# Transformer-style trunk with attention, pooling, causal convolution and feed-forward layers

A Trainium2 kernel in Tile, and a series of changes to it. Each change is traced through the code, then its result is given.

The kernel runs an even layer (attention heads and windowed pooling), a feed-forward layer, an odd layer (gated causal convolution) and a second feed-forward layer on 512 tokens of width 1024. Weights arrive by DMA into the three `wr` slots of pool `wp`; ScalarE rounds them into `wh`, and VectorE or GPSIMD forms the remainder `wl`, so that `products` needs three matmuls per term into a PSUM bank. In the even layer the generator `fill()` supplies projections, pooling and early output products between the attention blocks, with the TensorE order fixed by `tc.manual_schedule`. In the odd layer `Plan` simulates engine times and slots to choose an order, which `tc.manual_schedule` then fixes on all five engines. Elsewhere Tile orders the work by dependencies and the slots of each tag, except for VectorE in the normalisation after `Plan`, whose order a further `tc.manual_schedule` fixes.

## The inputs

The reference program's inputs, by name, type and shape:

~~~text
x: float32 [1, 512, 1024]
even_norm_g: float32 [1, 1024]
even_w_in: float32 [1, 1024, 2056]
even_b_f: float32 [1, 8]
even_q_norm_g: float32 [1, 64]
even_k_norm_g: float32 [1, 64]
even_w_pool: float32 [1, 4, 128, 128]
even_pool_scale: float32 [1, 512]
even_w_out: float32 [1, 1024, 1024]
odd_norm_g: float32 [1, 1024]
odd_w_pw1: float32 [1, 1024, 2048]
odd_dw_w: float32 [1, 31, 1024]
odd_dw_b: float32 [1, 1024]
odd_ln_g: float32 [1, 1024]
odd_ln_b: float32 [1, 1024]
odd_w_pw2: float32 [1, 1024, 1024]
ffn_norm_g: float32 [2, 1024]
ffn_w_up: float32 [2, 1024, 5632]
ffn_conv_w: float32 [2, 3, 5632]
ffn_conv_b: float32 [2, 5632]
ffn_w_down: float32 [2, 2816, 1024]
~~~

## The kernel

This version passes the check below. Parts that the changes do not touch are left out, as marked.

~~~python
import itertools
import math
from contextlib import ExitStack
import concourse.bass as bass
import concourse.tile as tile
from concourse import mybir
from concourse._compat import with_exitstack
from concourse.masks import make_identity
F32 = mybir.dt.float32
F32R = mybir.dt.float32r
AF = mybir.ActivationFunctionType
ALU = mybir.AluOpType
AX = mybir.AxisListType
P = 128
T = 512
D = 1024
KT = D // P
H = 8
HD = 64
TC = T // 32
NPAIR = H // 2
QB = T // P
DFF = 2816
FT = DFF // P
CW = 31
ENGINES = {"pe": mybir.EngineType.PE, "v": mybir.EngineType.DVE, "s": mybir.EngineType.Activation,
           "g": mybir.EngineType.Pool, "sp": mybir.EngineType.SP}
WINDOWS = (2, 4, 8, 16)
PAD = 16
EPS = 1e-6
MASKED = -1e30
_COLS = (
# ... lines 33 to 40 left out
NCOL = _n
FIRST = COL["odd_g"]
class Plan:
    def __init__(self, free, slots):
        self.free, self.tasks = dict(free), []
        self.slots = {k: [min(free.values())] * n for k, n in slots.items()}
    def add(self, engine, cost, key, fn, *after, lag=0.0, take=(), give=()):
        self.tasks.append((engine, cost, key, fn, after, lag, take, give))
        return len(self.tasks) - 1
    def issue(self):
        n = len(self.tasks)
        into, left, then = [min(self.free.values())] * n, [0] * n, [[] for _ in range(n)]
        for t, task in enumerate(self.tasks):
            for d in task[4]:
                left[t] += 1
                then[d].append(t)
        ready = [t for t in range(n) if left[t] == 0]
        while ready:
            can = []
            for t in ready:
                engine, _, key, _, _, _, take, _ = self.tasks[t]
                if all(self.slots[k] for k in take):
                    at = [into[t]] + [min(self.slots[k]) for k in take]
                    can.append((key, max(at + [self.free.get(engine, at[0])]), t))
            first = min(at for _, at, _ in can)
            _, at, t = min(c for c in can if c[1] <= first + 0.15)
            engine, cost, _, fn, _, lag, take, give = self.tasks[t]
            for k in take:
                self.slots[k].remove(min(self.slots[k]))
            for k in give:
                self.slots[k].append(at + cost)
            self.free[engine] = at + cost
            ready.remove(t)
            for d in then[t]:
                left[d] -= 1
                into[d] = max(into[d], at + cost + lag)
                if left[d] == 0:
                    ready.append(d)
            if fn is not None:
                fn()
@with_exitstack
def hybrid_trunk(ctx: ExitStack, tc: tile.TileContext, x, prm, w_qk, w_v, w_f, w_u, w_pool,
                 w_out, w_pw1, w_dw, w_pw2, w_up, w_down, out):
    nc = tc.nc
    V, S, G, PE = nc.vector, nc.scalar, nc.gpsimd, nc.tensor
    cst = ctx.enter_context(tc.tile_pool(name="cst", bufs=1))
    per = ctx.enter_context(tc.tile_pool(name="per", bufs=1))
    wp = ctx.enter_context(tc.tile_pool(name="wp", bufs=3))
    ps = ctx.enter_context(tc.tile_pool(name="ps", bufs=1, space=bass.MemoryType.PSUM))
    BANKS = {"ps": 3, "s": 4, "o": 1}
    def bank(tag="ps"):
        return ps.tile([P, T], F32, tag=tag, name="bank", bufs=BANKS[tag])
    turn = itertools.cycle(["ps", "s", "ps", "s", "ps", "s", "s", "o"])
    pt = cst.tile([P, NCOL], F32, name="pt")
    res = {"x": per.tile([P, KT, T], F32, tag="x", name="xr")}
    def col(name, i=0, n=1):
        c = COL[name] + i
        return pt[:, c:c + n]
    ones_m = cst.tile([P, P], F32, name="ones_m")
    V.memset(ones_m, 1.0 / D)
    eps = cst.tile([P, 1], F32, name="eps")
    V.memset(eps, EPS)
    warm = cst.tile([P, 1], F32, name="warm")
    S.activation(out=warm, in_=eps, func=AF.Copy)
    ident = cst.tile([P, P], F32, name="ident")
    make_identity(nc, ident)
    def load_raw(src, shape):
        raw = wp.tile([P, *shape], F32, tag="wr", name="raw", bufs=3)
        nc.sync.dma_start(out=raw, in_=src)
        return raw
    def w_high(raw, shape):
        wh = wp.tile([P, *shape], F32R, tag="wh", name="wh", bufs=3)
        S.activation(out=wh, in_=raw, func=AF.Copy)
        return wh
    def w_low(raw, wh, shape, on=V):
        wl = wp.tile([P, *shape], F32R, tag="wl", name="wl", bufs=3)
        on.tensor_tensor(out=wl, in0=raw, in1=wh.bitcast(F32), op=ALU.subtract)
        return wl
    def load_parts(raw, shape, on=V):
        wh = w_high(raw, shape)
        return wh, w_low(raw, wh, shape, on)
    def load(src, shape, on=V):
        return load_parts(load_raw(src, shape), shape, on)
    def products(acc, terms, first=True, last=True):
        n = len(terms)
        for i, (ah, al, bh, bl) in enumerate(terms):
            PE.matmul(acc, lhsT=ah, rhs=bh, start=(first and i == 0), stop=False)
            PE.matmul(acc, lhsT=ah, rhs=bl, start=False, stop=False)
            PE.matmul(acc, lhsT=al, rhs=bh, start=False, stop=(last and i == n - 1))
    def split(src, h, l, g=None):
        if g is None:
            S.activation(out=h, in_=src, func=AF.Copy)
            V.tensor_tensor(out=l, in0=src, in1=h.bitcast(F32), op=ALU.subtract)
        else:
            S.activation(out=h, in_=src, func=AF.Identity, scale=g)
            V.scalar_tensor_tensor(out=l, in0=src, scalar=g, in1=h.bitcast(F32),
                                   op0=ALU.mult, op1=ALU.subtract)
    def fold(src, pool):
        t = pool.tile([P, TC, 32], F32, tag="tt", name="fold")
        V.transpose(out=t.rearrange("p a b -> p (a b)"), in_=src)
        return t[:, :, 0:1]
    def unfold(dst, src):
        V.transpose(out=dst.rearrange("p (a b) -> p a b", b=32), in_=src.to_broadcast([P, TC, 32]))
    def inv_sqrt(src, pool, n=TC):
        r = pool.tile([P, 2 * TC, 1], F32, tag="r16", name="r16", bufs=2)[:, 0:n]
        S.activation(out=r, in_=src, func=AF.Sqrt, bias=eps)
        V.reciprocal(out=r, in_=r)
        return r
    class Normed:
        def __init__(self, gname, goff, tmp):
            self.g, self.goff, self.tmp = gname, goff, tmp
            self.h = per.tile([P, KT, T], F32R, tag="xh", name="xh")
            self.l = per.tile([P, KT, T], F32R, tag="xl", name="xl")
            self.s = per.tile([P, T], F32, tag="ssum", name="ssum")
            self.r = per.tile([P, T], F32, tag="rstd", name="rstd")
        def add(self, k):
            split(res["x"][:, k], self.h[:, k], self.l[:, k], col(self.g, self.goff + k))
            if k == 0:
                S.activation(out=self.s, in_=res["x"][:, k], func=AF.Square)
            else:
                sq = self.tmp.tile([P, T], F32, tag="tt", name="sq")
                S.activation(out=sq, in_=res["x"][:, k], func=AF.Square)
                V.tensor_tensor(out=self.s, in0=self.s, in1=sq, op=ALU.add)
        def finish(self):
            ms = bank("o")
            PE.matmul(ms, lhsT=ones_m, rhs=self.s, start=True, stop=True)
            m16 = fold(ms, self.tmp)
            r16 = inv_sqrt(m16, self.tmp)
            unfold(self.r, r16)
            return m16, r16
    def residual(acc, n, nxt):
        xn = res["x"][:, n]
        V.tensor_tensor(out=xn, in0=acc, in1=xn, op=ALU.add)
        if nxt is None:
            nc.sync.dma_start(out=out[:, n], in_=xn)
        else:
            nxt.add(n)
    own = [slice(0, HD), slice(HD, P)]
    def even_layer(next_norm):
        with tc.tile_pool(name="att", bufs=1) as at, tc.tile_pool(name="att2", bufs=2) as a2, \
                tc.tile_pool(name="att4", bufs=4) as a4:
# ... lines 182 to 186 left out
            raws = [wp.tile([P, KT, P], F32, tag="wr", name="raw", bufs=3) for _ in first_w]
            parts = [(wp.tile([P, KT, P], F32R, tag="wh", name="wh", bufs=3),
                      wp.tile([P, KT, P], F32R, tag="wl", name="wl", bufs=3)) for _ in first_w]
# ... lines 190 to 200 left out
            for k in range(KT):
# ... lines 202 to 208 left out
                for acc, (wh, wl) in zip(accs0, parts):
                    products(acc, [(wh[:, k], wl[:, k], nrm.h[:, k], nrm.l[:, k])],
                             first=(k == 0), last=(k == KT - 1))
            def steps(acc, wh, wl):
                for k in range(KT):
                    products(acc, [(wh[:, k], wl[:, k], nrm.h[:, k], nrm.l[:, k])],
                             first=(k == 0), last=(k == KT - 1))
                    yield
            def project(wh, wl):
                acc = bank()
                for _ in steps(acc, wh, wl):
                    pass
                return acc
            m16, r16 = nrm.finish()
            eps_x = at.tile([P, TC, 1], F32, name="eps_x")
            V.tensor_scalar(out=eps_x, in0=m16, scalar1=EPS, scalar2=EPS * EPS - EPS,
                            op0=ALU.mult, op1=ALU.add)
            rtok = at.tile([P, QB, 1], F32, name="rtok")
# ... lines 227 to 230 left out
            at.tile([P, 40], F32, name="gap0")
            ones_h = at.tile([P, P], F32, name="ones_h")
# ... lines 233 to 235 left out
            qg8 = at.tile([P, 1], F32, name="qg8")
            V.tensor_scalar(out=qg8, in0=col("q_g"), scalar1=1.0 / math.sqrt(HD), scalar2=None,
                            op0=ALU.mult)
            at.tile([P, 56], F32, name="gap1")
            ident_r = at.tile([P, P], F32R, name="ident_r")
            V.tensor_copy(out=ident_r, in_=ident)
            msk = at.tile([P, P], F32, name="msk")
# ... lines 243 to 245 left out
            msk_r = at.tile([P, P], F32R, name="msk_r")
            V.tensor_copy(out=msk_r, in_=msk)
            oth = [own[1], own[0]]
            qB = [at.tile([P, 2, T], F32R, name=f"qB{i}") for i in range(2)]
            f = at.tile([P, T], F32, tag="k0", name="f")
            V.tensor_tensor(out=f, in0=accs0[0], in1=nrm.r, op=ALU.mult)
            e = at.tile([P, T + 64], F32, tag="u", name="e")[:, 0:T]
# ... lines 253 to 258 left out
            c = at.tile([P, T], F32, tag="mx", name="c")
            V.memset(e, 1.0)
            V.tensor_tensor_scan(out=c, data0=e, data1=f, initial=0.0, op0=ALU.mult, op1=ALU.add)
            ch = at.tile([P, T], F32R, tag="mxh", name="ch")
            cl = at.tile([P, T], F32R, tag="mxl", name="cl")
            split(c, ch, cl)
            ch, cl = ch.bitcast(F32), cl.bitcast(F32)
            def rows_of(out, i):
                t = a4.tile([P, T], F32, tag="tt", name="rows")
                V.tensor_scalar(out=t, in0=ch, scalar1=col("rows", 3 * i),
                                scalar2=col("rows", 3 * i + 2), op0=ALU.mult, op1=ALU.add)
                V.scalar_tensor_tensor(out=out, in0=cl, scalar=col("rows", 3 * i + 1), in1=t,
                                       op0=ALU.mult, op1=ALU.add)
            rows_q = a4.tile([P, T], F32, tag="tt", name="rows_q")
# ... lines 273 to 276 left out
            rows_k = at.tile([P, T], F32, tag="k0", name="rows_k")
            rows_of(rows_k, 1)
            vhl = per.tile([P, KT, T], F32R, tag="x", name="vhl")
            vh, vl = vhl[:, 0:QB], vhl[:, QB:]
            def values():
                accs = [bank(t) for t in ("s",) * 4]
                for j in range(KT // 2):
                    wh, wl = load(w_v[:, 2 * j:2 * j + 2], [2, T])
                    for t in range(QB):
                        tk = slice(t * P, (t + 1) * P)
                        products(accs[t], [(nrm.h[:, k, tk], nrm.l[:, k, tk], wh[:, k - 2 * j],
                                            wl[:, k - 2 * j]) for k in (2 * j, 2 * j + 1)],
                                 first=(j == 0), last=(j == KT // 2 - 1))
                for t in range(QB):
                    split(accs[t], vh[:, t], vl[:, t], rtok[:, t])
            mh = at.tile([P, KT, T], F32R, name="mh")
            ml = at.tile([P, KT, T], F32R, name="ml")
            def square(acc):
                sq = a4.tile([P, T], F32, tag="tt", name="sq")
                S.activation(out=sq, in_=acc, func=AF.Square)
                return sq
            def mean_square(sq):
                ms = bank("o")
                PE.matmul(ms, lhsT=ones_h, rhs=sq, start=True, stop=True)
                return fold(ms, a4)
            def qk_finish(pr, acc_k, acc_q, m_k, m_q):
                m = at.tile([P, 4, TC, 1], F32, tag="m", name="m")[:, 0:2]
                V.tensor_tensor(out=m[:, 0], in0=m_k, in1=eps_x, op=ALU.add)
                V.tensor_tensor(out=m[:, 1], in0=m_q, in1=eps_x, op=ALU.add)
                r = inv_sqrt(m.rearrange("p a b o -> p (a b) o"), a4, 2 * TC)
                nrmd = []
                for i, (acc, g) in enumerate(((acc_k, col("k_g")), (acc_q, qg8))):
                    t = a4.tile([P, T], F32, tag="tt", name="fac")
                    unfold(t, r[:, i * TC:(i + 1) * TC])
                    V.scalar_tensor_tensor(out=t, in0=acc, scalar=g, in1=t, op0=ALU.mult,
                                           op1=ALU.mult)
                    nrmd.append(t)
                    yield
                kn, qn = nrmd
                kA = a2.tile([P, 2, T], F32R, tag="kA", name="kA")
                kB = a2.tile([P, 2, T], F32R, tag="kB", name="kB")
                qA = a2.tile([P, 2, T], F32R, tag="qA", name="qA")
                for b in range(2):
                    o, p = own[b], oth[b]
                    S.activation(out=kA[o, b], in_=kn[o], func=AF.Copy)
                    S.activation(out=qA[o, b], in_=qn[o], func=AF.Copy)
                    S.activation(out=qA[p, b], in_=qn[o], func=AF.Copy)
                    V.tensor_tensor(out=kA[p, b], in0=kn[o], in1=kA[o, b].bitcast(F32),
                                    op=ALU.subtract)
                    V.tensor_tensor(out=qB[pr % 2][o, b], in0=qn[o], in1=qA[o, b].bitcast(F32),
                                    op=ALU.subtract)
                    yield
                    G.tensor_copy(out=kB[o, b], in_=kA[o, b].bitcast(F32))
                    V.tensor_scalar(out=kB[p, b], in0=rows_k[p],
                                    scalar1=col("head", 2 * pr + b)[p], scalar2=None,
                                    op0=ALU.mult)
                    yield
                ready[pr] = kA, kB, qA, qB[pr % 2]
            def pool_mix(g, acc):
                w = WINDOWS[g]
                u = at.tile([P, T + 64], F32, tag="u", name="u")[:, 0:PAD + T]
# ... lines 338 to 341 left out
                while sh < w:
                    nx = a2.tile([P, PAD + T], F32, tag="us", name="us")
# ... lines 344 to 349 left out
                mx = at.tile([P, T], F32, tag="mx", name="mx")
# ... lines 351 to 357 left out
                xh = at.tile([P, T], F32R, tag="mxh", name="mxh")
                xl = at.tile([P, T], F32R, tag="mxl", name="mxl")
# ... lines 360 to 365 left out
                split(acc, mh[:, NPAIR + g], ml[:, NPAIR + g], col("pool_scale", g))
            def out_step(job, k, first, last):
                acc, wh, wl = job
                products(acc, [(wh[:, k], wl[:, k], mh[:, k], ml[:, k])], first, last)
            ready, started, did = {}, [], []
            EARLY = [(n, k) for k in (4, 5, 0, 1, 6, 2) for n in range(2)]
            EARLY += [(2, k) for k in (4, 5, 6, 0, 1, 2, 7)]
            jobs = [("k", 2), ("q", 2), ("u", 0), ("k", 3), ("q", 3), ("u", 1), ("u", 2),
                    ("u", 3)]
            source = {"k": lambda i: w_qk[4 + i], "q": lambda i: w_qk[i], "u": lambda i: w_u[i]}
            def fill():
                def fetch(n):
                    return load(source[jobs[n][0]](jobs[n][1]), [KT, P], G)
                later = [(1, finish1)]
                acc, sq, ms = {}, {}, {}
                w = fetch(0)
                for n, (kind, i) in enumerate(jobs):
                    nxt_w = fetch(n + 1) if n + 1 < len(jobs) else None
                    acc[kind] = bank()
                    for _ in steps(acc[kind], *w):
                        yield
                        later = [(t - 1, f) for t, f in later
                                 if t > 1 or next(f, later) is not later]
                    w = nxt_w
                    if kind == "u":
                        later.append((1, pool_mix(i, acc["u"])))
                        continue
                    sq[kind] = square(acc[kind])
                    def stats(kind=kind, i=i, got=dict(acc), sq=sq[kind]):
                        ms[kind] = mean_square(sq)
                        yield
                        if kind == "q":
                            yield from qk_finish(i, got["k"], got["q"], ms["k"], ms["q"])
                    later.append((3, stats()))
                for n, k in EARLY:
                    if n == 2 and later:
                        for _, f in later:
                            for _ in f:
                                yield
                        later = []
                    if n == len(started):
                        started.append((bank(), *load(w_out[n], [KT, P], G)))
                        did.append([])
                    out_step(started[n], k, not did[n], False)
                    did[n].append(k)
                    yield
                    later = [(t - 1, f) for t, f in later
                             if t > 1 or next(f, later) is not later]
                for _, f in later:
                    for _ in f:
                        yield
            m_k, m_q = mean_square(square(accs0[1])), mean_square(square(accs0[2]))
            for _ in qk_finish(0, accs0[1], accs0[2], m_k, m_q):
                pass
            values()
            accs1 = [project(*load(source[t](1), [KT, P])) for t in "kq"]
            m_k, m_q = mean_square(square(accs1[0])), mean_square(square(accs1[1]))
            finish1 = qk_finish(1, accs1[0], accs1[1], m_k, m_q)
            def logits(pr, b, qb):
                kA, kB, qA, qb_ = ready[pr]
                n = (qb + 1) * P
                tk = slice(qb * P, n)
                s = bank("s")
                sn = s[:, 0:n]
                PE.matmul(sn, lhsT=qA[:, b, tk], rhs=kA[:, b, 0:n], start=True, stop=False)
                PE.matmul(sn, lhsT=qb_[:, b, tk], rhs=kB[:, b, 0:n], start=False, stop=False)
                PE.matmul(s[:, tk], lhsT=ident_r, rhs=msk_r, start=False, stop=True)
                nm = a4.tile([P, 1], F32, tag="nm", name="nm")
                V.tensor_reduce(out=nm, in_=sn, axis=AX.X, op=ALU.max, negate=True)
                p = a4.tile([P, T], F32, tag="p", name="p", bufs=3)
                z = a4.tile([P, 1], F32, tag="z", name="z")
                S.activation(out=p[:, 0:n], in_=sn, func=AF.Exp, bias=nm, accum_out=z)
                V.reciprocal(out=z, in_=z)
                V.tensor_scalar(out=p[:, 0:n], in0=p[:, 0:n], scalar1=z, scalar2=None,
                                op0=ALU.mult)
                return p
            def turned(p, qb, ph, pl):
                pT = bank("s")
                for j in range(qb + 1):
                    PE.transpose(pT[:, j * P:(j + 1) * P], p[:, j * P:(j + 1) * P], ident)
                at_ = slice(qb, 4 * qb + 1, 3)
                with tc.high_priority():
                    split(pT[:, 0:(qb + 1) * P].rearrange("p (j q) -> p j q", q=P), ph[:, at_],
                          pl[:, at_])
            def weighted(pr, b, ph, pl):
                acc = bank("o")
                vc = slice(pr * P, (pr + 1) * P)
                for j in range(QB):
                    blk = slice(4 * j, 3 * j + QB)
                    products(acc[:, j * P:T], [(vh[:, j, vc], vl[:, j, vc], ph[:, blk], pl[:, blk])],
                             first=(j == 0), last=(j == QB - 1))
                split(acc[own[b]], mh[own[b], pr], ml[own[b], pr])
            PACE = 2.3
# ... lines 459 to 461 left out
            with tc.manual_schedule(engines={mybir.EngineType.PE}):
                pend = [logits(*items[0]), logits(*items[1])]
                after = None
                for i, (pr, b, qb) in enumerate(items):
                    if qb == QB - 1:
                        ph = at.tile([P, 13, P], F32R, tag="ph", name="ph")
                        pl = at.tile([P, 13, P], F32R, tag="pl", name="pl")
                    ahead = items[min(i + 2, len(items) - 1)]
                    while done < PACE * (i + 1) or ahead[0] not in ready:
                        done += 1
                        if next(fl, 0) == 0:
                            break
                    if i + 2 < len(items):
                        pend.append(logits(*ahead))
                    if after is not None:
                        weighted(*after)
                        after = None
                    turned(pend.pop(0), qb, ph, pl)
                    if qb == 0:
                        after = pr, b, ph, pl
                weighted(*after)
                for _ in fl:
                    pass
            res["x"] = per.tile([P, KT, T], F32, tag="x", name="xr")
            for k in range(KT):
                nc.sync.dma_start(out=res["x"][:, k], in_=x[:, k])
            nxt = next_norm()
            for n in range(KT):
                job = started[n] if n < len(started) else (bank(next(turn)),
                                                    *load(w_out[n], [KT, P]))
                done_k = did[n] if n < len(did) else []
                order = [k for k in (4, 5, 6, 0, 1, 2, 7, 3) if k not in done_k]
                for k in order:
                    out_step(job, k, not done_k and k == order[0], k == order[-1])
                residual(job[0], n, nxt)
            nxt.finish()
            return nxt
    FOURS = (0, 2, 1, 5, 3, 4, 5, 5)
    ON_G = (14, 11, 10, 9, 8, 5, 3, 2)
    APART = (0, 1, 2, 4, 5, 6, 7)
    def odd_layer(nrm, next_norm):
        with tc.tile_pool(name="cnv", bufs=1) as cv, tc.tile_pool(name="cnv2", bufs=2) as c2, \
                tc.tile_pool(name="cnv4", bufs=4) as c4, \
                tc.tile_pool(name="cnv6", bufs=6) as c6, \
                tc.tile_pool(name="cnvd", bufs=2, space=bass.MemoryType.DRAM) as dr:
            v = cv.tile([P, KT, T], F32, name="v")
            ones_t = cv.tile([P, P], F32R, name="ones_t")
            w4 = cv.tile([P, KT * 32], F32, name="w4")
            nc.sync.dma_start(out=w4, in_=w_dw)
            eye = cv.tile([P, 2, 32], F32, name="eye")[:, 0:1]
# ... lines 512 to 514 left out
            stack = [cv.tile([P, 4, CW + T], F32, name=f"stack{i}") for i in range(2)]
            for st in stack:
                G.memset(st[:, :, 0:CW], 0.0)
            sv = cv.tile([P, T], F32, name="sv")
            sq = cv.tile([P, T], F32, name="sqs")
            mus = cv.tile([P, T], F32, name="mus")
            rs = cv.tile([P, T], F32, name="rs")
            zh = cv.tile([P, KT, T], F32R, name="zh")
            dg = cv.tile([P, sum(FOURS), 4, 32], F32, tag="zl", name="dg")
            for i in range(KT):
                m0, m1 = sum(FOURS[:i]), sum(FOURS[:i + 1])
                if m0 < m1:
                    n = 4 * FOURS[i]
                    wi = w4[:, 32 * i:32 * i + n].rearrange("p (m o) -> p m o", o=1)
                    G.tensor_tensor(out=dg[:, m0:m1].rearrange("p m g c -> p (m g) c"),
                                    in0=eye.to_broadcast([P, n, 32]),
                                    in1=wi.to_broadcast([P, n, 32]), op=ALU.mult)
            V.memset(rs[:, 0:P], -1.0 / P)
            V.tensor_copy(out=ones_t, in_=rs[:, 0:P])
            v0, v0h, v0l = mus, zh[:, KT - 2], zh[:, KT - 1]
            plan = Plan({"pe": 0.0, "v": -4.0, "s": -4.0, "g": -4.0, "sp": -12.0},
                        {"raw": 3, "wh": 3, "wl": 3, "ps": 3, "s": 4, "o": 1, "a": 2, "tt": 2,
                         "u": 4, "d": 2, "stack0": 1, "stack1": 1, "y2": 2, "tap": 6})
            add = plan.add
            r_known = add(None, 0.0, 0.0, None, lag=5.0)
            squares = {}
            def conv(i, pivot, sums):
                mine = {}
                s0, s1 = 4 * FOURS[i], 4 * FOURS[i] + ON_G[i]
                y = v[:, i]
                def wcol(s):
                    return col("dw_w", i * CW + CW - 1 - s)
                def shifted(s):
                    return mine["u"][:, CW - s:CW - s + T]
                def gemm(j):
                    tag = ("ps", "ps", "ps", "o")[(2 * i + j) % 4]
                    def raw():
                        mine["raw", j] = load_raw(w_pw1[2 * i + j], [KT, P])
                    def high():
                        mine["wh", j] = w_high(mine["raw", j], [KT, P])
                    def low():
                        mine["wl", j] = w_low(mine["raw", j], mine["wh", j], [KT, P])
                    def mm():
                        mine["acc", j] = bank(tag)
                        wh, wl = mine["wh", j], mine["wl", j]
                        products(mine["acc", j], [(wh[:, k], wl[:, k], nrm.h[:, k], nrm.l[:, k])
                                                  for k in range(KT)])
                    key = i + 0.4 * j
                    t = add("sp", 1.4, key - 9.0, raw, lag=2.2, take=["raw"])
                    t = add("s", 0.95, key - 9.0, high, t, take=["wh"])
                    t = add("v", 1.14, key - 9.0, low, t, take=["wl"], give=["raw"])
                    return add("pe", 5.2, key - 6.2, mm, t, take=[tag], give=["wh", "wl"]), tag
                def times_r(j):
                    mine["g", j] = c2.tile([P, T], F32, tag=("a", "tt")[j], name="ab")
                    V.tensor_tensor(out=mine["g", j], in0=mine["acc", j], in1=nrm.r, op=ALU.mult)
                def sigmoid():
                    S.activation(out=mine["g", 1], in_=mine["g", 1], func=AF.Sigmoid)
                def zeros():
                    mine["u"] = c4.tile([P, CW + T], F32, tag="u", name="u")
                    G.memset(mine["u"][:, 0:CW], 0.0)
                def gated():
                    V.tensor_tensor(out=mine["u"][:, CW:], in0=mine["g", 0], in1=mine["g", 1],
                                    op=ALU.mult)
                (t0, tag0), (t1, tag1) = gemm(0), gemm(1)
                key = i - 2.8
                z = add("g", 0.06, key, zeros, take=["u"])
                t0 = add("v", 0.6, key, lambda: times_r(0), t0, r_known, take=["a"], give=[tag0])
                t1 = add("v", 0.6, key, lambda: times_r(1), t1, r_known, take=["tt"], give=[tag1])
                t1 = add("s", 0.55, key, sigmoid, t1)
                u = add("v", 0.6, key, gated, t0, t1, z, give=["a", "tt"])
                def spill():
                    mine["d"] = dr.tile([P, 3 + T], F32, tag="d", name="d")
                    nc.sync.dma_start(out=mine["d"], in_=mine["u"][:, CW - 3:])
                def fetch(n):
                    nc.sync.dma_start(out=stack[i % 2][fourth[n], :, CW:],
                                      in_=mine["d"][:, 3 - n:3 - n + T].rearrange(
                                          "(g c) t -> c g t", c=32))
                def mean(n):
                    if n == 0:
                        mine["c"] = bank("s")
                    PE.matmul(mine["c"], lhsT=ones_t, rhs=(v0h, v0l)[n], start=(n == 0), stop=False)
                def four(m):
                    for g in range(4):
                        PE.matmul(mine["c"][fourth[g]], lhsT=dg[:, sum(FOURS[:i]) + m, g],
                                  rhs=stack[i % 2][:, g, CW - 4 * m:CW - 4 * m + T],
                                  start=False, stop=(m == FOURS[i] - 1))
                used, parts = [], []
                if i > 0:
                    st = f"stack{i % 2}"
                    t = add("sp", 0.8, -9.0, spill, u, lag=2.2, take=["d"])
                    t = add(None, 0.0, 0.0, None, t, take=[st])
                    used = [add("sp", 0.4, -9.0, lambda n=n: fetch(n), t, lag=2.6)
                            for n in range(4)]
                    add(None, 0.0, 0.0, None, *used, give=["d"])
                    t = add("pe", 0.22, i - 2.0, lambda: mean(0), pivot[0], take=["s"])
                    t = add("pe", 0.22, i - 2.0, lambda: mean(1), pivot[1], t)
                    for m in range(FOURS[i]):
                        t = add("pe", 0.94, i - 2.0, lambda m=m: four(m), t, *used,
                                give=[st] * (m == FOURS[i] - 1))
                    parts.append(t)
                def begin_g():
                    mine["y2"] = c2.tile([P, T], F32, tag="y2", name="y2")
                    S.activation(out=mine["y2"], in_=shifted(s0), func=AF.Identity,
                                 scale=wcol(s0), bias=col("dw_b", i))
                def tap_s(s):
                    mine[s] = c6.tile([P, T], F32, tag="tap", name="tap")
                    S.activation(out=mine[s], in_=shifted(s), func=AF.Identity, scale=wcol(s))
                def tap_g(s):
                    G.tensor_tensor(out=mine["y2"], in0=mine["y2"], in1=mine[s], op=ALU.add)
                g = b = add("s", 0.6, i + 2.8, begin_g, u, take=["y2"])
                for s in range(s0 + 1, s1):
                    t = add("s", 0.61, i + 2.8, lambda s=s: tap_s(s), b, take=["tap"])
                    g = add("g", 1.23, i + 2.8, lambda s=s: tap_g(s), g, t, lag=0.1, give=["tap"])
                used.append(g)
                def begin_v(s):
                    mine["e"] = bank("s")
                    V.tensor_scalar(out=mine["e"], in0=shifted(s), scalar1=wcol(s), scalar2=None,
                                    op0=ALU.mult)
                def tap_v(s):
                    acc = mine["e" if i in APART else "c"]
                    V.scalar_tensor_tensor(out=acc, in0=shifted(s), scalar=wcol(s), in1=acc,
                                           op0=ALU.mult, op1=ALU.add)
                for s in range(s1, CW):
                    key = i + 1.3 + (2 * s >= s1 + CW)
                    if s == s1 and i in APART:
                        t = add("v", 0.67, key, lambda s=s: begin_v(s), u, lag=0.13, take=["s"])
                    else:
                        t = add("v", 0.67, key, lambda s=s: tap_v(s), u,
                                parts[0] if s == s1 else t, lag=0.13)
                used.append(t)
                add(None, 0.0, 0.0, None, *used, give=["u"])
                def total(out, acc, y2):
                    V.tensor_tensor(out=out, in0=mine[acc], in1=y2, op=ALU.add)
                def square():
                    squares[i] = c2.tile([P, T], F32, tag="a", name="sq")
                    S.activation(out=squares[i], in_=y, func=AF.Square)
                if i > 0:
                    key = i + 2.4
                    if i in APART:
                        g = add("v", 0.6, key, lambda: total(mine["y2"], "e", mine["y2"]), g, t,
                                give=["s"])
                        parts.append(g)
                    else:
                        parts += [g, t]
                    t = add("v", 0.6, key, lambda: total(y, "c", mine["y2"]), *parts,
                            give=["s", "y2"])
                    q = add("s", 0.55, key, square, t, take=["a"])
                    if i < KT - 1:
                        sums[0] = add("g", 1.23, i + 8.5, lambda: G.tensor_tensor(
                            out=sv, in0=sv, in1=y, op=ALU.add), t, sums[0])
                        sums[1] = add("g", 1.23, i + 8.5, lambda: G.tensor_tensor(
                            out=sq, in0=sq, in1=squares[i], op=ALU.add), q, sums[1], give=["a"])
                    return pivot, sums
                def high():
                    S.activation(out=v0h, in_=v0, func=AF.Copy)
                def low():
                    V.tensor_tensor(out=v0l, in0=v0, in1=v0h.bitcast(F32), op=ALU.subtract)
                def first_mean():
                    mine["c"] = bank("s")
                    PE.matmul(mine["c"], lhsT=ones_t, rhs=v0h, start=True, stop=False)
                    PE.matmul(mine["c"], lhsT=ones_t, rhs=v0l, start=False, stop=True)
                t = add("v", 0.6, -9.0, lambda: total(v0, "e", mine["y2"]), g, t,
                        give=["s", "y2"])
                h = add("s", 0.55, -9.0, high, t)
                l = add("v", 0.6, -9.0, low, h)
                t = add("pe", 0.43, -9.0, first_mean, l, take=["s"])
                t = add("v", 0.6, -9.0, lambda: total(y, "c", v0), t, give=["s"])
                return (h, l), [
                    add("g", 1.83, 5.0, lambda: G.tensor_copy(out=sv, in_=y), t),
                    add("s", 0.55, 1.0, lambda: S.activation(out=sq, in_=y, func=AF.Square), t)]
            pivot, sums = None, None
            for i in range(KT):
                pivot, sums = conv(i, pivot, sums)
            with tc.manual_schedule(engines=set(ENGINES.values())):
                plan.issue()
            S.activation(out=warm, in_=eps, func=AF.Sqrt)
            mu = bank("s")
            PE.matmul(mu, lhsT=ones_m, rhs=sv, start=True, stop=False)
            m2 = bank("o")
            PE.matmul(m2, lhsT=ones_m, rhs=sq, start=True, stop=False)
            PE.matmul(mu, lhsT=ones_m, rhs=v[:, KT - 1], start=False, stop=True)
            PE.matmul(m2, lhsT=ones_m, rhs=squares[KT - 1], start=False, stop=True)
            zl = cv.tile([P, KT, T], F32R, tag="zl", name="zl")
            def less_mean(k):
                V.tensor_tensor(out=v[:, k], in0=v[:, k], in1=mus, op=ALU.subtract)
            def parts_of(k):
                y, g, b = v[:, k], col("ln_g", k), col("ln_b", k)
                V.tensor_tensor(out=y, in0=y, in1=rs, op=ALU.mult)
                S.activation(out=zh[:, k], in_=y, func=AF.Silu, scale=g, bias=b)
                S.activation(out=y, in_=y, func=AF.Silu, scale=g, bias=b)
            def low_part(k):
                V.tensor_tensor(out=zl[:, k], in0=v[:, k], in1=zh[:, k].bitcast(F32),
                                op=ALU.subtract)
            with tc.manual_schedule(engines={ENGINES["v"]}):
                mu16 = fold(mu, c2)
                var = cv.tile([P, TC, 1], F32, name="var")
# ... lines 711 to 728 left out
            def half(n, k0):
                w = load(w_pw2[n:n + 2, :, k0:k0 + K2].rearrange("n p k c -> p n k c"), [2, K2, P])
                return [[(w[0][:, i, k], w[1][:, i, k], zh[:, k0 + k], zl[:, k0 + k])
                         for k in range(K2)] for i in range(2)]
            terms = half(0, 0) + half(2, 0) + half(4, 0)
            accs = [bank(t) for t in ("ps", "ps", "ps", "s", "s", "s")]
            for k in range(K2):
                for n in range(6):
                    ah, al, bh, _ = terms[n][k]
                    PE.matmul(accs[n], lhsT=ah, rhs=bh, start=(k == 0), stop=False)
                    PE.matmul(accs[n], lhsT=al, rhs=bh, start=False, stop=False)
                for n in range(6):
                    ah, _, _, bl = terms[n][k]
                    PE.matmul(accs[n], lhsT=ah, rhs=bl, start=False, stop=False)
            for n in (0, 2, 4):
                terms = half(n, K2)
                for i in range(2):
                    products(accs[n + i], terms[i], first=False)
                    residual(accs[n + i], n + i, nxt)
            for n in (6, 7):
# ... lines 749 to 754 left out
    def ffn(layer, nrm, next_norm):
        with tc.tile_pool(name="ffn", bufs=1) as fp, tc.tile_pool(name="ffn2", bufs=2) as f2:
            ah = fp.tile([P, FT, T], F32R, name="ah")
            al = fp.tile([P, FT, T], F32R, name="al")
            for i in range(FT):
                ys = []
                for j in range(2):
# ... lines 762 to 766 left out
                    u = f2.tile([P, T], F32, tag="tt", name="u")
                    V.tensor_tensor(out=u, in0=acc, in1=nrm.r, op=ALU.mult)
                    y = f2.tile([P, T], F32, tag=f"y{j}", name="y")
# ... lines 770 to 791 left out
    tmp = ctx.enter_context(tc.tile_pool(name="tmp", bufs=2))
# ... lines 793 to 795 left out
    ffn(1, n3, lambda fp: None)
def _tiles(w, order=None):
    k, n = w.shape
    t = w.reshape(k // P, P, n // P, P).transpose(2, 1, 0, 3)
    return t if order is None else t[order]
def _columns(v):
    return v.reshape(-1, P).T
def kernel(**inputs):
# ... lines 804 to 808 left out
    A = H * HD
# ... lines 810 to 856 left out
    for name, arr in arrays.items():
        arr = np.ascontiguousarray(arr)
        given[f"in_{name}"] = arr
        args.append(nc.dram_tensor(f"in_{name}", arr.shape, mybir.dt.from_np(arr.dtype),
                                   kind="ExternalInput").ap())
    args.append(nc.dram_tensor("out_0", (P, KT, T), F32, kind="ExternalOutput").ap())
# ... lines 863 to 868 left out
~~~

## The check

Each version is built for the chip and then run in the instruction-level simulator with its race detector on. The run must end, and the outputs must be finite and agree with the reference within bounds. A version can fail by a data race (a PSUM bank conflict among them), a semaphore race, a deadlock, NaN or inf, wrong values, a read of memory that it has not written, or a refusal by the build. The simulator fills memory that was never written with NaN and refuses most reads of bytes that still belong to an earlier tile. Tile gives a tile its slot at its first write; tiles of one tag take their slots in the order in which the code first writes them, while other ready work may be reordered; a deadlock over slots is found when the kernel is built.

## Change 1, to the kernel above

~~~diff
--- before.py
+++ after.py
@@ -375,7 +375,7 @@
             source = {"k": lambda i: w_qk[4 + i], "q": lambda i: w_qk[i], "u": lambda i: w_u[i]}
             def fill():
                 def fetch(n):
-                    return load(source[jobs[n][0]](jobs[n][1]), [KT, P], G)
+                    return load(source[jobs[n][0]](jobs[n][1]), [KT, P])
                 later = [(1, finish1)]
                 acc, sq, ms = {}, {}, {}
                 w = fetch(0)
@@ -397,6 +397,7 @@
                         if kind == "q":
                             yield from qk_finish(i, got["k"], got["q"], ms["k"], ms["q"])
                     later.append((3, stats()))
+                w = [load(w_out[0], [KT, P])]
                 for n, k in EARLY:
                     if n == 2 and later:
                         for _, f in later:
@@ -404,8 +405,11 @@
                                 yield
                         later = []
                     if n == len(started):
-                        started.append((bank(), *load(w_out[n], [KT, P], G)))
+                        started.append((bank(), *(w.pop() if n < 2 else load_parts(raw, [KT, P]))))
                         did.append([])
+                        if n == 0:
+                            w.append(load(w_out[1], [KT, P]))
+                            raw = load_raw(w_out[2], [KT, P])
                     out_step(started[n], k, not did[n], False)
                     did[n].append(k)
                     yield
@@ -436,8 +440,7 @@
                 z = a4.tile([P, 1], F32, tag="z", name="z")
                 S.activation(out=p[:, 0:n], in_=sn, func=AF.Exp, bias=nm, accum_out=z)
                 V.reciprocal(out=z, in_=z)
-                V.tensor_scalar(out=p[:, 0:n], in0=p[:, 0:n], scalar1=z, scalar2=None,
-                                op0=ALU.mult)
+                S.activation(out=p[:, 0:n], in_=p[:, 0:n], func=AF.Copy, scale=z)
                 return p
             def turned(p, qb, ph, pl):
                 pT = bank("s")
@@ -482,13 +485,18 @@
                 weighted(*after)
                 for _ in fl:
                     pass
+            raws = [load_raw(w_out[3], [KT, P])]
             res["x"] = per.tile([P, KT, T], F32, tag="x", name="xr")
             for k in range(KT):
                 nc.sync.dma_start(out=res["x"][:, k], in_=x[:, k])
+                if k in (1, 3):
+                    raws.append(load_raw(w_out[len(raws) + 3], [KT, P]))
             nxt = next_norm()
             for n in range(KT):
-                job = started[n] if n < len(started) else (bank(next(turn)),
-                                                    *load(w_out[n], [KT, P]))
+                if n >= len(started):
+                    raw = raws.pop(0) if raws else load_raw(w_out[n], [KT, P])
+                    started.append((bank(next(turn)), *load_parts(raw, [KT, P])))
+                job = started[n]
                 done_k = did[n] if n < len(did) else []
                 order = [k for k in (4, 5, 6, 0, 1, 2, 7, 3) if k not in done_k]
                 for k in order:
~~~

The change moves low-part subtractions and softmax normalisation to other engines and fetches several `w_out` tiles earlier, some alongside the reload of `x`. Two things are to be checked: whether the `wr`, `wh` and `wl` slots held by early `w_out` loads always leave what `pool_mix` and later loads need, and whether each tile from `raws.pop(0)` holds the `w_out[n]` for its own `n`.

`fill()` writes `wh` and `wl` of `w_out[0]` just before the `EARLY` loop and those of `w_out[1]` in its first pass, where `raw = load_raw(w_out[2], [KT, P])` also takes a `wr` slot. The `wh` and `wl` tiles stay held, because k 7 and 3 come only in the final loop. The block `if n == 2 and later:` runs every generator to its end before `load_parts(raw, [KT, P])` writes the third pair. While generators run, `w_out` therefore holds two of three `wh` and `wl` slots and one of three `wr` slots. A load made there has at least one of each left to it, and `w_out[2]` takes the third pair afterwards.

`raws` starts with `w_out[3]`. At k = 1 its length is 1, so `len(raws) + 3` selects `w_out[4]`; at k = 3 it selects `w_out[5]`. These fill three `wr` slots. `started` has three entries, so n = 3, 4 and 5 pop in that order, while 6 and 7 load their own. Iterations 0 to 2 have by then issued the last products of the held pairs, which returns their slots.

Verdict: it passes the check.

Result: the version passed the check.

## Change 2, to the kernel above

This one passes the check and is taken as given; a later change starts from it.

~~~diff
--- before.py
+++ after.py
@@ -560,12 +560,13 @@
                         products(mine["acc", j], [(wh[:, k], wl[:, k], nrm.h[:, k], nrm.l[:, k])
                                                   for k in range(KT)])
                     key = i + 0.4 * j
-                    t = add("sp", 1.4, key - 9.0, raw, lag=2.2, take=["raw"])
-                    t = add("s", 0.95, key - 9.0, high, t, take=["wh"])
-                    t = add("v", 1.14, key - 9.0, low, t, take=["wl"], give=["raw"])
-                    return add("pe", 5.2, key - 6.2, mm, t, take=[tag], give=["wh", "wl"]), tag
+                    t = add("sp", 1.0, key - 9.0, raw, lag=3.3, take=["raw"])
+                    t = add("s", 1.05, key - 9.0, high, t, take=["wh"])
+                    t = add("v", 1.25, key - 9.0, low, t, take=["wl"], give=["raw"])
+                    return add("pe", 5.44, key - 6.2, mm, t, take=[tag], give=["wh", "wl"]), tag
                 def times_r(j):
-                    mine["g", j] = c2.tile([P, T], F32, tag=("a", "tt")[j], name="ab")
+                    mine["g", j] = c2.tile([P, T], F32, tag="tt", name="ab") if j else \
+                        mine["acc", 0]
                     V.tensor_tensor(out=mine["g", j], in0=mine["acc", j], in1=nrm.r, op=ALU.mult)
                 def sigmoid():
                     S.activation(out=mine["g", 1], in_=mine["g", 1], func=AF.Sigmoid)
@@ -577,11 +578,11 @@
                                     op=ALU.mult)
                 (t0, tag0), (t1, tag1) = gemm(0), gemm(1)
                 key = i - 2.8
-                z = add("g", 0.06, key, zeros, take=["u"])
-                t0 = add("v", 0.6, key, lambda: times_r(0), t0, r_known, take=["a"], give=[tag0])
-                t1 = add("v", 0.6, key, lambda: times_r(1), t1, r_known, take=["tt"], give=[tag1])
-                t1 = add("s", 0.55, key, sigmoid, t1)
-                u = add("v", 0.6, key, gated, t0, t1, z, give=["a", "tt"])
+                z = add("g", 0.13, key, zeros, take=["u"])
+                t0 = add("v", 0.7, key, lambda: times_r(0), t0, r_known)
+                t1 = add("v", 0.7, key, lambda: times_r(1), t1, r_known, take=["tt"], give=[tag1])
+                t1 = add("s", 0.63, key, sigmoid, t1, lag=0.05)
+                u = add("v", 0.7, key, gated, t0, t1, z, lag=0.05, give=[tag0, "tt"])
                 def spill():
                     mine["d"] = dr.tile([P, 3 + T], F32, tag="d", name="d")
                     nc.sync.dma_start(out=mine["d"], in_=mine["u"][:, CW - 3:])
@@ -601,13 +602,13 @@
                 used, parts = [], []
                 if i > 0:
                     st = f"stack{i % 2}"
-                    t = add("sp", 0.8, -9.0, spill, u, lag=2.2, take=["d"])
+                    t = add("sp", 0.5, -9.0, spill, u, lag=2.2, take=["d"])
                     t = add(None, 0.0, 0.0, None, t, take=[st])
-                    used = [add("sp", 0.4, -9.0, lambda n=n: fetch(n), t, lag=2.6)
+                    used = [add("sp", 0.45, -9.0, lambda n=n: fetch(n), t, lag=4.0)
                             for n in range(4)]
                     add(None, 0.0, 0.0, None, *used, give=["d"])
-                    t = add("pe", 0.22, i - 2.0, lambda: mean(0), pivot[0], take=["s"])
-                    t = add("pe", 0.22, i - 2.0, lambda: mean(1), pivot[1], t)
+                    t = add("pe", 0.23, i - 2.0, lambda: mean(0), pivot[0], take=["s"])
+                    t = add("pe", 0.23, i - 2.0, lambda: mean(1), pivot[1], t)
                     for m in range(FOURS[i]):
                         t = add("pe", 0.94, i - 2.0, lambda m=m: four(m), t, *used,
                                 give=[st] * (m == FOURS[i] - 1))
@@ -628,8 +629,7 @@
                 used.append(g)
                 def begin_v(s):
                     mine["e"] = bank("s")
-                    V.tensor_scalar(out=mine["e"], in0=shifted(s), scalar1=wcol(s), scalar2=None,
-                                    op0=ALU.mult)
+                    S.activation(out=mine["e"], in_=shifted(s), func=AF.Identity, scale=wcol(s))
                 def tap_v(s):
                     acc = mine["e" if i in APART else "c"]
                     V.scalar_tensor_tensor(out=acc, in0=shifted(s), scalar=wcol(s), in1=acc,
@@ -637,9 +637,9 @@
                 for s in range(s1, CW):
                     key = i + 1.3 + (2 * s >= s1 + CW)
                     if s == s1 and i in APART:
-                        t = add("v", 0.67, key, lambda s=s: begin_v(s), u, lag=0.13, take=["s"])
+                        t = add("s", 0.75, key, lambda s=s: begin_v(s), u, lag=0.13, take=["s"])
                     else:
-                        t = add("v", 0.67, key, lambda s=s: tap_v(s), u,
+                        t = add("v", 0.75, key, lambda s=s: tap_v(s), u,
                                 parts[0] if s == s1 else t, lag=0.13)
                 used.append(t)
                 add(None, 0.0, 0.0, None, *used, give=["u"])
@@ -651,18 +651,18 @@
                 if i > 0:
                     key = i + 2.4
                     if i in APART:
-                        g = add("v", 0.6, key, lambda: total(mine["y2"], "e", mine["y2"]), g, t,
+                        g = add("v", 0.7, key, lambda: total(mine["y2"], "e", mine["y2"]), g, t,
                                 give=["s"])
                         parts.append(g)
                     else:
                         parts += [g, t]
-                    t = add("v", 0.6, key, lambda: total(y, "c", mine["y2"]), *parts,
+                    t = add("v", 0.7, key, lambda: total(y, "c", mine["y2"]), *parts,
                             give=["s", "y2"])
-                    q = add("s", 0.55, key, square, t, take=["a"])
+                    q = add("s", 0.63, key, square, t, take=["a"])
                     if i < KT - 1:
-                        sums[0] = add("g", 1.23, i + 8.5, lambda: G.tensor_tensor(
+                        sums[0] = add("g", 1.28, i + 8.5, lambda: G.tensor_tensor(
                             out=sv, in0=sv, in1=y, op=ALU.add), t, sums[0])
-                        sums[1] = add("g", 1.23, i + 8.5, lambda: G.tensor_tensor(
+                        sums[1] = add("g", 1.28, i + 8.5, lambda: G.tensor_tensor(
                             out=sq, in0=sq, in1=squares[i], op=ALU.add), q, sums[1], give=["a"])
                     return pivot, sums
                 def high():
@@ -732,6 +732,9 @@
                          for k in range(K2)] for i in range(2)]
             terms = half(0, 0) + half(2, 0) + half(4, 0)
             accs = [bank(t) for t in ("ps", "ps", "ps", "s", "s", "s")]
+            for _ in range(20):
+                PE.matmul(accs[0][:, 0:P], lhsT=ones_m, rhs=squares[KT - 1][:, 0:P], start=True,
+                          stop=True)
             for k in range(K2):
                 for n in range(6):
                     ah, al, bh, _ = terms[n][k]
~~~

## Change 3, on top of change 2

This one passes the check and is taken as given; a later change starts from it.

~~~diff
--- before.py
+++ after.py
@@ -622,10 +622,10 @@
                     S.activation(out=mine[s], in_=shifted(s), func=AF.Identity, scale=wcol(s))
                 def tap_g(s):
                     G.tensor_tensor(out=mine["y2"], in0=mine["y2"], in1=mine[s], op=ALU.add)
-                g = b = add("s", 0.6, i + 2.8, begin_g, u, take=["y2"])
+                g = b = add("s", 0.8, i + 2.8, begin_g, u, take=["y2"])
                 for s in range(s0 + 1, s1):
-                    t = add("s", 0.61, i + 2.8, lambda s=s: tap_s(s), b, take=["tap"])
-                    g = add("g", 1.23, i + 2.8, lambda s=s: tap_g(s), g, t, lag=0.1, give=["tap"])
+                    t = add("s", 0.71, i + 2.8, lambda s=s: tap_s(s), b, take=["tap"])
+                    g = add("g", 1.5, i + 2.8, lambda s=s: tap_g(s), g, t, lag=0.1, give=["tap"])
                 used.append(g)
                 def begin_v(s):
                     mine["e"] = bank("s")
~~~

## Change 4, on top of change 1

~~~diff
--- before.py
+++ after.py
@@ -375,7 +375,7 @@
             source = {"k": lambda i: w_qk[4 + i], "q": lambda i: w_qk[i], "u": lambda i: w_u[i]}
             def fill():
                 def fetch(n):
-                    return load(source[jobs[n][0]](jobs[n][1]), [KT, P])
+                    return load(source[jobs[n][0]](jobs[n][1]), [KT, P], G)
                 later = [(1, finish1)]
                 acc, sq, ms = {}, {}, {}
                 w = fetch(0)
@@ -405,11 +405,8 @@
                                 yield
                         later = []
                     if n == len(started):
-                        started.append((bank(), *(w.pop() if n < 2 else load_parts(raw, [KT, P]))))
+                        started.append((bank(), *load(w_out[n], [KT, P], G)))
                         did.append([])
-                        if n == 0:
-                            w.append(load(w_out[1], [KT, P]))
-                            raw = load_raw(w_out[2], [KT, P])
                     out_step(started[n], k, not did[n], False)
                     did[n].append(k)
                     yield
@@ -440,7 +437,8 @@
                 z = a4.tile([P, 1], F32, tag="z", name="z")
                 S.activation(out=p[:, 0:n], in_=sn, func=AF.Exp, bias=nm, accum_out=z)
                 V.reciprocal(out=z, in_=z)
-                S.activation(out=p[:, 0:n], in_=p[:, 0:n], func=AF.Copy, scale=z)
+                V.tensor_scalar(out=p[:, 0:n], in0=p[:, 0:n], scalar1=z, scalar2=None,
+                                op0=ALU.mult)
                 return p
             def turned(p, qb, ph, pl):
                 pT = bank("s")
~~~

The change returns the loads in `fetch` and `started` to GPSIMD and the softmax scaling to VectorE, while the load of `w_out[0]` into `w` stays. Two things are to be checked: whether the `wh` and `wl` tiles of `w`, which no matmul reads, free their slots for the loads after them, and whether `raws` still supplies `w_out[n]` for each `n` from `len(started)`.

`w = [load(w_out[0], [KT, P])]` writes one `wr`, one `wh` and one `wl` tile. The only reader of that `wh` is the subtraction in `w_low`, and the `wl` has no reader. A tile is released once every instruction that accesses it is done, so the subtraction itself ends both, and no later line keeps them. `started.append((bank(), *load(w_out[n], [KT, P], G)))` loads `w_out[0]` and `w_out[1]` anew, which holds two of three `wh` and `wl` slots. The block `if n == 2 and later:` finishes the generators before `w_out[2]` takes the third. The Trainium skill's PSUM page bars GPSIMD from PSUM; `raw`, `wh` and `wl` are SBUF tiles of `wp`.

`raws` begins with `w_out[3]`, and lengths 1 and 2 at k = 1 and 3 add `w_out[4]` and `w_out[5]`: three tiles in three `wr` slots. `len(started)` is 3, so n = 3, 4, 5 pop their own tiles, and n = 6, 7 find the list empty and load `w_out[n]`.

Verdict: it passes the check.

Result: the version passed the check.

## Change 5, on top of change 3

~~~diff
--- before.py
+++ after.py
@@ -560,13 +560,12 @@
                         products(mine["acc", j], [(wh[:, k], wl[:, k], nrm.h[:, k], nrm.l[:, k])
                                                   for k in range(KT)])
                     key = i + 0.4 * j
-                    t = add("sp", 1.0, key - 9.0, raw, lag=3.3, take=["raw"])
-                    t = add("s", 1.05, key - 9.0, high, t, take=["wh"])
-                    t = add("v", 1.25, key - 9.0, low, t, take=["wl"], give=["raw"])
-                    return add("pe", 5.44, key - 6.2, mm, t, take=[tag], give=["wh", "wl"]), tag
+                    t = add("sp", 1.4, key - 9.0, raw, lag=2.2, take=["raw"])
+                    t = add("s", 0.95, key - 9.0, high, t, take=["wh"])
+                    t = add("v", 1.14, key - 9.0, low, t, take=["wl"], give=["raw"])
+                    return add("pe", 5.2, key - 6.2, mm, t, take=[tag], give=["wh", "wl"]), tag
                 def times_r(j):
-                    mine["g", j] = c2.tile([P, T], F32, tag="tt", name="ab") if j else \
-                        mine["acc", 0]
+                    mine["g", j] = c2.tile([P, T], F32, tag=("a", "tt")[j], name="ab")
                     V.tensor_tensor(out=mine["g", j], in0=mine["acc", j], in1=nrm.r, op=ALU.mult)
                 def sigmoid():
                     S.activation(out=mine["g", 1], in_=mine["g", 1], func=AF.Sigmoid)
~~~

The change restores the earlier `gemm` cost estimates and makes `times_r(0)` write an SBUF tile of tag `a` again instead of its PSUM bank. Two things are to be checked: whether the plan's `take` and `give` lists account for every tile of tag `a` that `times_r` and `square` write, and whether `plan.issue()` completes with `tag0` given only at `gated`.

`square` writes tag `a` under `take=["a"]`, and the second GPSIMD sum gives it back. The task `t0 = add("v", 0.7, key, lambda: times_r(0), t0, r_known)` takes nothing, yet `times_r(0)` now writes a `c2` tile of tag `a`, which has two slots. The plan can therefore issue it while two squares hold both. Giving `tag0` at `gated` only holds the bank past its last reader; it does not supply the missing `a` slot.

The sums have key `i + 8.5`. `tap_g` has `i + 2.8`, and its lag of 0.1 lies inside the 0.15 window of `issue()`; `zeros` has `i - 2.8`. GPSIMD's order thus puts a square's sum behind later channels' taps and `zeros`, and `manual_schedule` fixes all five orders.

VectorE stops at `times_r(0)`, two of two `a` slots being held by squares. Their sums stand behind a `zeros` on GPSIMD that wants a `u` slot, four of four held. Those `u` tiles wait for `gated` and `tap_v` work kept back by the stopped VectorE. The circle is closed.

Verdict: it deadlocks.

Result: the version deadlocked.

~~~text
DeadlockException: Deadlock detected!
Tile ab_5330 (needed by I-5331, InstTensorTensor from kernel.py::569) is waiting for a slot of tag 'a' of pool 'cnv2' (bufs=2); all of that tag's slots are held by sq_5156, sq_5307.
Tile u_5404 (needed by I-5405, InstMemset from kernel.py::574) is waiting for a slot of tag 'u' (without tag= or offset=, a tile's tag is its name) of pool 'cnv4' (bufs=4); all of that tag's slots are held by u_4553, u_4969, u_5110, u_5273.
Tile y2_5407 (needed by I-5408, InstActivation from kernel.py::617) is waiting for a slot of tag 'y2' (without tag= or offset=, a tile's tag is its name) of pool 'cnv2' (bufs=2); all of that tag's slots are held by y2_5160, y2_5312.
[cut]
~~~
